# Re-spacing block 0's front steps among the projection tiles, and moving the sample-token spread and row-index selection into the last block's expert loop

A Trainium2 kernel in raw Bass, reviewed for correctness before it was run.

## The reference

~~~python
import jax, jax.numpy as jnp
from jax import lax
import numpy as np
D_MODEL = 1024
BATCH = 1
SEQ = 1024
DEPTH = 1
DEC_BATCH = 8
DEC_SEQ = 1
PAST_LEN = 1024
PAGE_SIZE = 128
D_MIX = D_MODEL
RET_HEADS = 4
RET_DK = 128
RET_DV = 128
RET_QK_WIDTH = RET_HEADS * RET_DK
RET_WIDTH = RET_HEADS * RET_DV
RET_CHUNK = 128
ROPE_BASE = 10000.0
SWA_Q_HEADS = 8
SWA_KV_HEADS = 2
SWA_HD = 64
SWA_GROUP = SWA_Q_HEADS // SWA_KV_HEADS
SWA_WIDTH = SWA_Q_HEADS * SWA_HD
SWA_KV_WIDTH = SWA_KV_HEADS * SWA_HD
WINDOW = 128
SWA_BLOCK = WINDOW
IN_WIDTHS = (RET_QK_WIDTH, RET_QK_WIDTH, RET_WIDTH, RET_WIDTH, SWA_WIDTH, SWA_KV_WIDTH, SWA_KV_WIDTH)
D_IN = sum(IN_WIDTHS)
IN_SPLITS = tuple(int(v) for v in np.cumsum(IN_WIDTHS)[:-1])
PEER_HEADS = 8
PEER_N_KEYS = 128
PEER_N_EXPERTS = PEER_N_KEYS * PEER_N_KEYS
PEER_D_QUERY = 256
PEER_D_HALF = PEER_D_QUERY // 2
PEER_TOPK = 16
PEER_BLOCK = 128
RMS_EPS = 1e-6
kernel_name = "hymba_retention_swa_sink_peer_step"
def rms_norm(x, g):
    xf = x.astype(jnp.float32)
    y = xf * lax.rsqrt(jnp.mean(xf * xf, axis=-1, keepdims=True) + RMS_EPS)
    return (y * g.astype(jnp.float32)).astype(x.dtype)
def rotate_pairs(x, pos):
    half = x.shape[-1] // 2
    inv = 1.0 / (ROPE_BASE ** jnp.linspace(0.0, 1.0, half, dtype=jnp.float32))
    ang = pos.astype(jnp.float32)[:, None] * inv[None, :]
    cos = jnp.cos(ang)[:, None, :].astype(x.dtype)
    sin = jnp.sin(ang)[:, None, :].astype(x.dtype)
    xr = x.reshape(*x.shape[:-1], half, 2)
    x1, x2 = xr[..., 0], xr[..., 1]
    return jnp.stack([x1 * cos - x2 * sin, x1 * sin + x2 * cos], axis=-1).reshape(x.shape)
def project_in(xn, w_in, pos):
    b, l, _ = xn.shape
    qr, kr, vr, gr, qs, ks, vs = jnp.split(xn @ w_in, IN_SPLITS, axis=-1)
    qr = rotate_pairs(qr.reshape(b, l, RET_HEADS, RET_DK), pos)
    kr = rotate_pairs(kr.reshape(b, l, RET_HEADS, RET_DK), pos) * (RET_DK ** -0.5)
    vr = vr.reshape(b, l, RET_HEADS, RET_DV)
    qs = qs.reshape(b, l, SWA_Q_HEADS, SWA_HD)
    ks = ks.reshape(b, l, SWA_KV_HEADS, SWA_HD)
    vs = vs.reshape(b, l, SWA_KV_HEADS, SWA_HD)
    return qr, kr, vr, gr, qs, ks, vs
def ret_log_decay():
    return jnp.log(1.0 - 2.0 ** (-5.0 - jnp.arange(RET_HEADS, dtype=jnp.float32)))
def retention_chunk(q, k, v, state):
    L = q.shape[1]
    lg = ret_log_decay()
    t = jnp.arange(L, dtype=jnp.float32)
    diff = t[:, None] - t[None, :]
    causal = diff >= 0
    dmask = jnp.where(causal[None], jnp.exp(jnp.where(causal, diff, 0.0)[None] * lg[:, None, None]), 0.0)
    scores = jnp.einsum('blhd,bmhd->bhlm', q, k) * dmask.astype(q.dtype)[None]
    o = jnp.einsum('bhlm,bmhe->blhe', scores, v)
    q_decay = jnp.exp((t + 1.0)[:, None] * lg[None, :]).astype(q.dtype)
    o = o + jnp.einsum('blhd,bhde->blhe', q, state) * q_decay[None, :, :, None]
    k_decay = jnp.exp((L - 1.0 - t)[:, None] * lg[None, :]).astype(q.dtype)
    new_state = (state * jnp.exp(L * lg).astype(q.dtype)[None, :, None, None]
                 + jnp.einsum('blhd,blhe->bhde', k * k_decay[None, :, :, None], v))
    return o, new_state
def retention_prompt(q, k, v):
    b, s = q.shape[0], q.shape[1]
    nc = s // RET_CHUNK
    to_chunks = lambda a: jnp.moveaxis(a.reshape(b, nc, RET_CHUNK, *a.shape[2:]), 1, 0)
    s0 = jnp.zeros((b, RET_HEADS, RET_DK, RET_DV), v.dtype)
    def step(st, qkv):
        o, st = retention_chunk(qkv[0], qkv[1], qkv[2], st)
        return st, o
    s_final, o = lax.scan(step, s0, (to_chunks(q), to_chunks(k), to_chunks(v)))
    return jnp.moveaxis(o, 0, 1).reshape(b, s, RET_HEADS, RET_DV), s_final
def retention_output(o, g):
    of = o.astype(jnp.float32)
    of = of * lax.rsqrt(jnp.mean(of * of, axis=-1, keepdims=True) + RMS_EPS)
    o = of.astype(o.dtype).reshape(*o.shape[:2], RET_WIDTH)
    return o * jax.nn.silu(g)
def sink_attention(q, k, v, q_pos, k_pos, sinks):
    qg = q.reshape(*q.shape[:-2], SWA_KV_HEADS, SWA_GROUP, SWA_HD)
    s = jnp.einsum('...qkgd,...skd->...kgqs', qg, k).astype(jnp.float32) * (SWA_HD ** -0.5)
    rel = q_pos[..., :, None] - k_pos[..., None, :]
    mask = (rel >= 0) & (rel < WINDOW) & (k_pos[..., None, :] >= 0)
    s = jnp.where(mask[..., None, None, :, :], s, -jnp.inf)
    sink = sinks.astype(jnp.float32).reshape(SWA_KV_HEADS, SWA_GROUP, 1, 1)
    m = jnp.maximum(jnp.max(s, axis=-1, keepdims=True), sink)
    p = jnp.exp(s - m)
    p = p / (jnp.sum(p, axis=-1, keepdims=True) + jnp.exp(sink - m))
    o = jnp.einsum('...kgqs,...skd->...qkgd', p.astype(v.dtype), v)
    return o.reshape(*q.shape[:-2], SWA_WIDTH)
def swa_prompt(q, k, v, sinks):
    b, s = q.shape[0], q.shape[1]
    nb = s // SWA_BLOCK
    qb = q.reshape(b, nb, SWA_BLOCK, SWA_Q_HEADS, SWA_HD)
    kb = k.reshape(b, nb, SWA_BLOCK, SWA_KV_HEADS, SWA_HD)
    vb = v.reshape(b, nb, SWA_BLOCK, SWA_KV_HEADS, SWA_HD)
    prev = lambda a: jnp.concatenate([jnp.zeros_like(a[:, :1]), a[:, :-1]], axis=1)
    kk = jnp.concatenate([prev(kb), kb], axis=2)
    vv = jnp.concatenate([prev(vb), vb], axis=2)
    pos_b = jnp.arange(s, dtype=jnp.int32).reshape(nb, SWA_BLOCK)
    k_pos = jnp.concatenate([pos_b - SWA_BLOCK, pos_b], axis=1)
    o = sink_attention(qb, kk, vv, pos_b, k_pos, sinks)
    return o.reshape(b, s, SWA_WIDTH)
def peer_block(xt, peer_w_q, peer_sub_keys, peer_u, peer_v):
    t = xt.shape[0]
    q = (xt @ peer_w_q).reshape(t, PEER_HEADS, 2, PEER_D_HALF)
    s = jnp.einsum('thcd,hcnd->thcn', q, peer_sub_keys).astype(jnp.float32)
    sv, si = lax.top_k(s, PEER_TOPK)
    cand = sv[..., 0, :, None] + sv[..., 1, None, :]
    cand_idx = si[..., 0, :, None] * PEER_N_KEYS + si[..., 1, None, :]
    best, sel = lax.top_k(cand.reshape(t, PEER_HEADS, PEER_TOPK * PEER_TOPK), PEER_TOPK)
    idx = jnp.take_along_axis(cand_idx.reshape(t, PEER_HEADS, PEER_TOPK * PEER_TOPK), sel, axis=-1)
    gates = jax.nn.softmax(best, axis=-1).astype(xt.dtype)
    h = jnp.einsum('thkd,td->thk', peer_u[idx], xt)
    a = jax.nn.gelu(h, approximate=False) * gates
    return jnp.einsum('thk,thkd->td', a, peer_v[idx])
def peer_ffn(x, peer_w_q, peer_sub_keys, peer_u, peer_v):
    shape = x.shape
    xt = x.reshape(-1, shape[-1])
    t = xt.shape[0]
    nb = -(-t // PEER_BLOCK)
    xt = jnp.pad(xt, ((0, nb * PEER_BLOCK - t), (0, 0))).reshape(nb, PEER_BLOCK, shape[-1])
    out = lax.map(lambda xb: peer_block(xb, peer_w_q, peer_sub_keys, peer_u, peer_v), xt)
    return out.reshape(-1, shape[-1])[:t].reshape(shape)
def finish_layer(x, o_ret, g_ret, o_swa, w_out, norm2_g, peer_w_q, peer_sub_keys, peer_u, peer_v, final_g):
    h = x + jnp.concatenate([retention_output(o_ret, g_ret), o_swa], axis=-1) @ w_out
    h = h + peer_ffn(rms_norm(h, norm2_g), peer_w_q, peer_sub_keys, peer_u, peer_v)
    return rms_norm(h, final_g)
def setup_inputs(seed: int = 0) -> dict:
    key = jax.random.key(seed)
    ks = jax.random.split(key, 15)
    f = jnp.float32
    nrm = lambda k, shp, sc: jax.random.normal(k, shp, f) * sc
    return {
        "x_prompt": nrm(ks[0], (BATCH, SEQ, D_MODEL), 1.0),
        "x_sample": nrm(ks[1], (DEC_BATCH, DEC_SEQ, D_MODEL), 1.0),
        "state_ret": nrm(ks[2], (DEC_BATCH, RET_HEADS, RET_DK, RET_DV), 1.0),
        "cache_swa_k": nrm(ks[3], (DEC_BATCH, WINDOW, SWA_KV_HEADS, SWA_HD), 1.0),
        "cache_swa_v": nrm(ks[4], (DEC_BATCH, WINDOW, SWA_KV_HEADS, SWA_HD), 1.0),
        "norm1_g": 1.0 + nrm(ks[5], (D_MODEL,), 0.02),
        "w_in": nrm(ks[6], (D_MODEL, D_IN), D_MODEL ** -0.5),
        "swa_sinks": nrm(ks[7], (SWA_Q_HEADS,), 0.5),
        "w_out": nrm(ks[8], (D_MIX, D_MODEL), D_MIX ** -0.5),
        "norm2_g": 1.0 + nrm(ks[9], (D_MODEL,), 0.02),
        "peer_w_q": nrm(ks[10], (D_MODEL, PEER_HEADS * PEER_D_QUERY), D_MODEL ** -0.5),
        "peer_sub_keys": nrm(ks[11], (PEER_HEADS, 2, PEER_N_KEYS, PEER_D_HALF), PEER_D_HALF ** -0.5),
        "peer_u": nrm(ks[12], (PEER_N_EXPERTS, D_MODEL), D_MODEL ** -0.5),
        "peer_v": nrm(ks[13], (PEER_N_EXPERTS, D_MODEL), PEER_HEADS ** -0.5),
        "final_g": 1.0 + nrm(ks[14], (D_MODEL,), 0.02),
    }
def reference(x_prompt, x_sample, state_ret, cache_swa_k, cache_swa_v, norm1_g, w_in, swa_sinks,
              w_out, norm2_g, peer_w_q, peer_sub_keys, peer_u, peer_v, final_g):
    y_p = x_prompt
    y_s = x_sample
    for _ in range(DEPTH):
        s_len = y_p.shape[1]
        pos_p = jnp.arange(s_len, dtype=jnp.int32)
        qr, kr, vr, gr, qs, ks, vs = project_in(rms_norm(y_p, norm1_g), w_in, pos_p)
        o_ret, state_ret_p = retention_prompt(qr, kr, vr)
        o_swa = swa_prompt(qs, ks, vs, swa_sinks)
        swa_k_p = ks[:, -WINDOW:]
        swa_v_p = vs[:, -WINDOW:]
        y_p = finish_layer(y_p, o_ret, gr, o_swa, w_out, norm2_g, peer_w_q, peer_sub_keys,
                           peer_u, peer_v, final_g)
        d_len = y_s.shape[1]
        pos_s = PAST_LEN + jnp.arange(d_len, dtype=jnp.int32)
        qr, kr, vr, gr, qs, ks, vs = project_in(rms_norm(y_s, norm1_g), w_in, pos_s)
        o_ret, state_ret_s = retention_chunk(qr, kr, vr, state_ret.astype(vr.dtype))
        kk = jnp.concatenate([cache_swa_k.astype(ks.dtype), ks], axis=1)
        vv = jnp.concatenate([cache_swa_v.astype(vs.dtype), vs], axis=1)
        k_pos = jnp.concatenate([PAST_LEN - WINDOW + jnp.arange(WINDOW, dtype=jnp.int32), pos_s])
        o_swa = sink_attention(qs, kk, vv, pos_s, k_pos, swa_sinks)
        swa_k_s = kk[:, -WINDOW:]
        swa_v_s = vv[:, -WINDOW:]
        y_s = finish_layer(y_s, o_ret, gr, o_swa, w_out, norm2_g, peer_w_q, peer_sub_keys,
                           peer_u, peer_v, final_g)
    return (y_p, y_s, state_ret_p, swa_k_p, swa_v_p, state_ret_s, swa_k_s, swa_v_s)
_drawn_inputs = setup_inputs
def setup_inputs(seed=0):
    import zlib
    import numpy as np
    out = dict(_drawn_inputs(seed))
    spreads = {}
    factors = {'swa_sinks': 30.469, 'final_g': 8.122}
    for name, (base, spread) in spreads.items():
        noise = np.random.default_rng([zlib.crc32(name.encode()), seed]).standard_normal(out[name].shape)
        drawn = base * np.exp(spread * noise) if base else spread * noise
        out[name] = __import__('jax').numpy.asarray(drawn.astype(out[name].dtype))
    for name, factor in factors.items():
        out[name] = (out[name] * factor).astype(out[name].dtype)
    return out
~~~

## The kernel before

This version passed the check below.

Parts that the change does not touch are left out, as marked.

~~~python
from contextlib import ExitStack
import numpy as np
import concourse.bass as bass
from concourse import mybir
F32 = mybir.dt.float32
U32 = mybir.dt.uint32
ALU = mybir.AluOpType
ACT = mybir.ActivationFunctionType
AX = mybir.AxisListType.X
P = 128
D = 1024
KC = D // P
SEQ = 1024
NB = SEQ // P
NS = 8
NTOK = SEQ + NS
RH, HD = 4, 128
QH, KVH, SD = 8, 2, 64
GRP = QH // KVH
D_IN = 4 * RH * HD + QH * SD + 2 * KVH * SD
C_Q, C_K, C_V, C_G = 0, 512, 1024, 1536
C_QS, C_KS, C_VS = 2048, 2560, 2688
C_MIX = C_G
PH, TK, NK = 8, 16, 128
NHC = 2 * PH
NSC = NHC * NK
SLOTS = PH * TK
HALF = SLOTS // 2
RING = 8
ROWW = 2 * D
GROUPS = SLOTS // RING
PAIR = 2
PAIRS = RING // PAIR
NCH = 8
CW = D_IN // NCH
BANKS = 4
STG = 4
TILES = NB + 1
FIRST = 2 * NCH
REST = (NB - 1) * NCH
EPS = 1e-6
K_SCALE = HD ** -0.5
S_SCALE = SD ** -0.5
LOG_DECAY = np.log(1.0 - 2.0 ** (-5.0 - np.arange(RH)))
STEP_DECAY = [float(v) for v in np.exp(LOG_DECAY)]
BLOCK_DECAY = [float(v) for v in np.exp(P * LOG_DECAY)]
MASKED = -1e30
TAKEN = -3.0e38
class Steps:
    def __init__(self, eng, sem):
        self.eng, self.sem, self.n, self.base = eng, sem, 0, 0
    def did(self, ins):
        self.n += 1
        ins.then_inc(self.sem, 1)
    def sync(self):
        self.eng.wait_ge(self.sem, self.base + self.n)
    def enter(self, turn, per):
        self.first, self.per = self.n, per
        self.base = turn * per
    def leave(self, turns):
        assert self.n - self.first == self.per, (self.n - self.first, self.per)
        self.base, self.n = 0, self.first + turns * self.per
def hold(eng, sem, count):
    eng.wait_ge(sem, count)
    eng.nop(nofuse=True)
def build(nc, A, out):
    ctx = ExitStack()
    with ctx:
        def sb(name, shape, dt=F32):
            return ctx.enter_context(nc.sbuf_tensor(name, shape, dt))
        def sem(name):
            return ctx.enter_context(nc.semaphore(name))
        ring = sb("ring", [P, RING * ROWW])
        keyw = sb("keyw", [P, KC, NSC])
        wo = sb("wo", [P, KC, D])
        proj = sb("proj", [P, D_IN])
        work = sb("work", [P, 2 * D])
        h = sb("h", [P, D])
        x2g = sb("x2g", [P, D])
        g2b = sb("g2b", [P, D])
        gfb = sb("gfb", [P, D])
        qsT = sb("qsT", [P, 512])
        kTb = sb("kTb", [P, 2 * P])
        vprev = sb("vprev", [P, P])
        state = sb("state", [P, RH, HD])
        dmaskT = sb("dmaskT", [P, RH, P])
        wmask = sb("wmask", [P, 2 * P])
        ident = sb("ident", [P, P])
        idx = sb("idx", [P, SLOTS], U32)
        gates = sb("gates", [P, SLOTS])
        idxg = sb("idxg", [P, SLOTS], U32)
        gateg = sb("gateg", [P, SLOTS])
# ... lines 93 to 95 left out
        ps = ctx.enter_context(nc.psum_tensor("ps", [P, 8, 512], F32))
        acc = ps[:, 0:2, :].rearrange("p a b -> p (a b)")
        F = [ps[:, 2 + i, :] for i in range(6)]
        def FF(a, b):
            return ps[:, 2 + a:2 + b, :].rearrange("p a b -> p (a b)")
        row_u = [ring[:, r * ROWW:r * ROWW + D] for r in range(RING)]
        row_v = [ring[:, r * ROWW + D:(r + 1) * ROWW] for r in range(RING)]
        row = [ring[:, r * ROWW:(r + 1) * ROWW] for r in range(RING)]
        x2, xT = work[:, 0:D], work[:, D:2 * D]
        rope = qsT[:, 0:256]
        at = [0]
        def cols(n):
            at[0] += n
            return small[:, at[0] - n:at[0]]
        g1c, qdec, kdec, sinkb, iota16 = cols(8), cols(4), cols(4), cols(8), cols(16)
        ssq, rstd, mx, nmx, rs, es, rden = cols(4), cols(4), cols(8), cols(8), cols(8), cols(8), cols(8)
# ... lines 112 to 118 left out
        def part(n):
            o1[0] += n
            return ring[:, o1[0] - n:o1[0]]
        xTrest = part(KC * (NB - 1) * P).rearrange("p (k t) -> p k t", k=KC)
        wbuf = [part(KC * CW).rearrange("p (k n) -> p k n", k=KC) for _ in range(2)]
# ... lines 124 to 141 left out
        def token_rows(n):
            return NS if n == 1 else P
        def tokens_T(n, k):
            if n < 2:
                return xTfirst[:, k, n * P:n * P + token_rows(n)]
            return xTrest[:, k, (n - 2) * P:(n - 1) * P]
        ld_first, ld_const, ld_skT = sem("ld_first"), sem("ld_const"), sem("ld_skT")
# ... lines 149 to 180 left out
        proj_d = nc.dram_tensor("proj_scratch", [NTOK, D_IN], F32).ap()
# ... lines 182 to 186 left out
        N_CONST = 8 + NS
# ... lines 188 to 191 left out
        def _(sp):
# ... lines 193 to 197 left out
            def load_w(n):
                if n >= 2:
                    sp.wait_ge(pj_mm, 2 * (n - 1) if n - 2 < NCH else FIRST + (NB - 1) * (n - 1 - NCH))
                c = n % NCH
                sp.dma_start(wbuf[n % 2], w_in_v[:, :, c * CW:(c + 1) * CW]).then_inc(ld_w[n % 2], 16)
# ... lines 203 to 280 left out
            def load_columns(b):
                sp.dma_start(proj[:], proj_d[bass.ds(b * P, P), :]).then_inc(ld_proj, 16)
                sp.dma_start(rope, A["c_rope"][bass.ds(b * P, P), :]).then_inc(ld_proj, 16)
            def load_residual(b):
                sp.wait_ge(residual_in, b)
                sp.dma_start(h[:], x_p[bass.ds(b * P, P), :]).then_inc(ld_res, 16)
            def store_y(b):
                sp.wait_ge(y_ready, b + 1)
                sp.dma_start(y_p[bass.ds(b * P, P), :], xT).then_inc(st_y, 16)
            sp.wait_ge(topk_done, 2)
            load_columns(1)
# ... lines 292 to 302 left out
            sp.dma_start(out[2][0].rearrange("h d e -> d h e"), state[:]).then_inc(st_misc, 16)
            sp.dma_start(qsT[0:NS, 0:P], A["c_spread"]).then_inc(sm["sel"], 16)
            sp.dma_start(qsT[:, P:2 * P + NS], A["c_pick"]).then_inc(sm["sel"], 16)
            sp.wait_ge(y_ready, NB)
            sp.dma_start(y_p[(NB - 1) * P:NB * P, :], xT).then_inc(st_y, 16)
            sp.wait_ge(y_ready, NB + 1)
            sp.dma_start(y_s, work[0:NS, 0:D]).then_inc(st_y, 16)
# ... lines 310 to 312 left out
        def _(pool):
# ... lines 314 to 319 left out
            with pool.Fori(0, NB) as b:
                for half in range(2):
                    hold(pool, topk_done, b * 2 + (half + 1))
                    own = slice(half * HALF, (half + 1) * HALF)
                    nc.gpsimd.tensor_copy(idxg[:, own], idx[:, own]).then_inc(idx_taken, 1)
                    hold(pool, idx_taken, b * 2 + (half + 1))
                    with pool.Fori(0, PH // 2) as hd:
                        for part_ in range(2):
# ... lines 328 to 332 left out
                            for r in range(RING):
                                hold(pool, used, b * SLOTS + hd * TK + (half * HALF + c0 + r + 1))
                                fetch(r, c0 + r)
            pool.wait_ge(sm["idx8"], 1)
            for hd in range(PH):
                hold(pool, used, NB * SLOTS + hd + 1)
# ... lines 339 to 342 left out
        def _(pe):
# ... lines 344 to 394 left out
            SA, SB = F[0], F[1]
            sq = sT[:, 64:96].rearrange("p (i s) -> p i s", i=GRP)
            def sample(step):
                if step == 2:
                    pe.wait_ge(sm["roped"], 1)
# ... lines 400 to 462 left out
            def transposes(b):
# ... lines 464 to 467 left out
                for j in range(4):
                    T(F[2][:, j * P:(j + 1) * P], proj[:, C_QS + j * P:C_QS + (j + 1) * P])
                T(F[3][:, 0:P], proj[:, C_KS:C_VS]).then_inc(qsT_mm, 1)
            def retention_scores(b):
                pe.wait_ge(qkT_out, b + 1)
# ... lines 473 to 490 left out
            def window_scores(b):
                pe.wait_ge(mixr_ready, b + 1)
                for j in range(KVH):
                    for i in range(GRP):
                        bank = F[2 + 2 * j + i // 2]
                        mm = nc.tensor.matmul(bank[:, i % 2 * 256:i % 2 * 256 + 256],
                                              qsT[j * SD:(j + 1) * SD, i * P:(i + 1) * P],
                                              kTb[j * SD:(j + 1) * SD, :], start=True, stop=True)
                mm.then_inc(sw_mm, 1)
# ... lines 500 to 506 left out
            def window_values(b):
                pe.wait_ge(pT_out, b * 2 + 2)
                for j in range(KVH):
                    for i in range(GRP):
                        o = F[4][:, (j * GRP + i) * SD:(j * GRP + i + 1) * SD]
                        pT = work[:, j * D + i * 256:j * D + (i + 1) * 256]
                        nc.tensor.matmul(o, pT[:, 0:P], vprev[:, j * SD:(j + 1) * SD], start=True, stop=False)
                        mm = nc.tensor.matmul(o, pT[:, P:2 * P], proj[:, C_VS + j * SD:C_VS + (j + 1) * SD],
                                              start=False, stop=True)
                mm.then_inc(sw_o, 1)
            def mix_transposes(b):
                pe.wait_ge(mixs_ready, b + 1)
                for k in range(KC):
                    t = T(FF(0, 2)[:, k * P:(k + 1) * P], proj[:, C_MIX + k * P:C_MIX + (k + 1) * P])
                t.then_inc(mixT_mm, 1)
            def output_projection(b, n, rows=P):
                if rows == P and n == 0:
                    pe.wait_ge(mixT_out, b + 1)
                for k in range(KC):
                    lhsT = xT[:, k * P:(k + 1) * P] if rows == P else mixTs[:, k * NS:(k + 1) * NS]
                    mm = nc.tensor.matmul(F[2 + n][0:rows, :], lhsT, wo[:, k, n * 512:(n + 1) * 512],
                                          start=(k == 0), stop=(k == KC - 1))
                mm.then_inc(o_mm, 1)
            def token_transposes2(b, rows=P):
                pe.wait_ge(x2_ready, b + 1)
                for k in range(KC):
                    t = T(FF(0, 2)[:, k * P:k * P + rows], x2[0:rows, k * P:(k + 1) * P], rows)
                t.then_inc(x2T_mm, 1)
            def key_scores(b, n, rows=P):
                if n == 0:
                    pe.wait_ge(x2T_out, b + 1)
                for k in range(KC):
                    mm = nc.tensor.matmul(F[2 + n][0:rows, :], xT[:, k * P:k * P + rows],
                                          keyw[:, k, n * 512:(n + 1) * 512],
                                          start=(k == 0), stop=(k == KC - 1))
                mm.then_inc(sc_mm, 1)
            def front_mid(step, b, rows=P):
                if step == 9:
                    output_projection(b, 1, rows)
                elif step == 11:
                    key_scores(b, 1, rows)
                elif step == 12:
                    key_scores(b, 3, rows)
            def front(step, b, rows=P):
                if step == 1:
                    transposes(b)
                elif step == 2:
                    retention_scores(b)
                elif step == 3:
                    retention_values(b)
                elif step == 4:
                    window_scores(b)
                elif step == 5:
                    window_transposes(b)
                elif step == 6:
                    window_values(b)
                elif step == 7:
                    mix_transposes(b)
                elif step == 8:
                    output_projection(b, 0, rows)
                elif step == 9:
                    token_transposes2(b, rows)
                elif step == 10:
                    key_scores(b, 0, rows)
                elif step == 11:
                    key_scores(b, 2, rows)
            def add_residual(b):
                for n in range(2):
                    mm = nc.tensor.matmul(acc[:, n * 512:(n + 1) * 512], ident[:], h[:, n * 512:(n + 1) * 512],
                                          start=True, stop=False, skip_group_check=True)
                mm.then_inc(residual_in, 1)
            def add_experts(b, g, pairs=range(PAIRS)):
                for p in pairs:
                    pe.wait_ge(diags, b * (GROUPS * PAIRS) + (g * PAIRS + p + 1))
                    for r in range(p * PAIR, (p + 1) * PAIR):
                        for n in range(2):
                            mm = nc.tensor.matmul(acc[:, n * 512:(n + 1) * 512], row_u[r][:, 0:P],
                                                  row_v[r][:, n * 512:(n + 1) * 512],
                                                  start=False, stop=False, skip_group_check=True)
                        mm.then_inc(used, 1)
            pe.wait_ge(zeroed, 1)
            pe.wait_ge(keyw_out, 2 * NHC + 2)
            for q in range(REST):
                project_rest(q)
                place = (q + 1) // 2 if q % 2 else 0
                sample(place)
                if place == 9:
                    pe.wait_ge(sm["vb_used"], NS)
                if place - SAMPLE_STEPS == 8:
                    pe.wait_ge(ld_wo, 16)
                if place:
                    front_mid(place - SAMPLE_STEPS, 0)
                    front(place - SAMPLE_STEPS, 0)
            pe.wait_ge(pj_out, FIRST + REST)
            add_residual(0)
            add_experts(0, 0)
            with pe.Fori(0, NB - 1) as b:
                for g in range(1, GROUPS):
                    add_experts(b, g, range(0, 2))
                    front_mid(g, b + 1)
                    add_experts(b, g, range(2, PAIRS))
                    front(g, b + 1)
                pe.wait_ge(acc_out, b + 1)
                add_residual(b + 1)
                add_experts(b + 1, 0)
            for g in range(1, GROUPS):
                add_experts(NB - 1, g, range(0, 2))
                if g >= SAMPLE_STEP:
                    front_mid(g + 8 - SAMPLE_STEP, NB, NS)
                add_experts(NB - 1, g, range(2, PAIRS))
                if g >= SAMPLE_STEP:
                    front(g + 8 - SAMPLE_STEP, NB, NS)
            pe.wait_ge(sm["spread"], 1)
            pe.wait_ge(sm["sel"], 32)
            spread = qsT[0:NS, 0:P]
            for n in range(2):
                nc.tensor.matmul(F[n], spread, x2[0:NS, n * 512:(n + 1) * 512], start=True, stop=True)
            nc.tensor.matmul(F[2][:, 0:P], spread, xT[0:NS, 0:P], start=True, stop=True)
            nc.tensor.matmul(F[2][:, P:2 * P], spread, gates[0:NS, :], start=True, stop=True
                             ).then_inc(sm["rowsx"], 1)
            pe.wait_ge(acc_out, NB)
            for n in range(2):
                mm = nc.tensor.matmul(acc[0:NS, n * 512:(n + 1) * 512], ident[0:NS, 0:NS],
                                      h[0:NS, n * 512:(n + 1) * 512], start=True, stop=False, skip_group_check=True)
            mm.then_inc(residual_in, 1)
            for p in range(PAIRS):
                pe.wait_ge(diags, NB * GROUPS * PAIRS + p + 1)
                for r in range(p * PAIR, (p + 1) * PAIR):
                    for n in range(2):
                        mm = nc.tensor.matmul(acc[0:NS, n * 512:(n + 1) * 512], row_u[r][:, 0:NS],
                                              row_v[r][:, n * 512:(n + 1) * 512],
                                              start=False, stop=(r == RING - 1), skip_group_check=True)
                    mm.then_inc(used, 1)
        @block.scalar
        def _(act):
            me = Steps(act, act_steps)
            def copy(o, i, **kw_):
                return nc.scalar.activation(o, i, ACT.Copy, **kw_)
            roots = Steps(act, root_in)
            def root(o):
                roots.n += 1
                roots.sync()
                nc.scalar.activation(o, o, ACT.Sqrt).then_inc(root_out, 1)
            def tokens_in(n):
                act.wait_ge(xn_T, n + 1)
                for k in range(KC):
                    ins = copy(tokens_T(n, k), acc[:, k * P:k * P + token_rows(n)], scale=g1c[:, k:k + 1])
                ins.then_inc(xn_out, 1)
            def first_out(c, n):
                tile = 2 * c + n
                act.wait_ge(pj_mm, tile + 1)
                dst, rows = (proj, projs)[n], token_rows(n)
                copy(dst[0:rows, c * CW:(c + 1) * CW], F[tile % BANKS][0:rows, 0:CW]).then_inc(pj_out, 1)
            def rest_out(q):
                act.wait_ge(pj_mm, FIRST + q + 1)
                if q >= STG:
# ... lines 663 to 675 left out
            for c in range(NCH):
# ... lines 677 to 683 left out
                keyw_out_(2 * c + 1)
            def sample(step):
                if step == 2:
                    act.wait_ge(sm["qT"], 1)
# ... lines 688 to 718 left out
            def transposes_out(b):
                act.wait_ge(qkT_mm, b + 1)
                copy(xT, FF(0, 2)).then_inc(qkT_out, 1)
                act.wait_ge(qsT_mm, b + 1)
                me.did(copy(kTb[:, 0:P], kTb[:, P:2 * P]))
                me.sync()
                me.did(copy(kTb[:, P:2 * P], F[3][:, 0:P]))
                copy(qsT[:], F[2]).then_inc(qsT_out, 1)
            def silu(b):
                act.wait_ge(ret_mm, b + 1)
                nc.scalar.activation(x2[:, 0:512], proj[:, C_G:C_G + 512], ACT.Silu).then_inc(silu_ready, 1)
                root(rstd)
            def window_exp(b):
# ... lines 732 to 740 left out
            def mix_out(b):
                act.wait_ge(sw_o, b + 1)
                copy(vprev[:], proj[:, C_VS:D_IN])
                act.wait_ge(mixT_mm, b + 1)
                copy(xT, FF(0, 2)).then_inc(mixT_out, 1)
            def tokens_out(b, rows=P):
                act.wait_ge(x2T_mm, b + 1)
                src, dst = FF(0, 2), xT
                if rows < P:
                    src = src.rearrange("p (k t) -> p k t", k=KC)[:, :, 0:rows]
                    dst = dst.rearrange("p (k t) -> p k t", k=KC)[:, :, 0:rows]
                copy(dst, src).then_inc(x2T_out, 1)
            def scores_out(b, half, rows=P):
                act.wait_ge(sc_mm, b * 4 + (2 * half + 2))
                copy(proj[0:rows, half * D:(half + 1) * D], FF(2 + 2 * half, 4 + 2 * half)[0:rows, :]
                     ).then_inc(sc_out, 1)
            def gates_exp(b, half, rows=P):
                act.wait_ge(best_shift, b * 2 + (half + 1))
                part_ = gates[0:rows, half * HALF:(half + 1) * HALF]
                nc.scalar.activation(part_, part_, ACT.Exp).then_inc(best_exp, 1)
            def front(step, b, rows=P):
                if step == 2:
                    transposes_out(b)
                elif step == 4:
                    silu(b)
                elif step == 5:
                    window_exp(b)
                elif step == 6:
                    probs_out(b)
                elif step == 8 and rows == P:
                    mix_out(b)
                elif step == 9:
                    root(hs2[0:rows, :])
                elif step == 10:
                    tokens_out(b, rows)
                elif step == 11:
                    scores_out(b, 0, rows)
                elif step == 12:
                    scores_out(b, 1, rows)
                elif step in (13, 15):
                    gates_exp(b, step // 15, rows)
            def expert_gelus(b, g):
                for p in range(PAIRS):
                    act.wait_ge(dots, b * (GROUPS * PAIRS) + (g * PAIRS + p + 1))
                    nc.scalar.activation(gel[:, p * PAIR:(p + 1) * PAIR], dot[:, p * PAIR:(p + 1) * PAIR],
                                         ACT.Gelu).then_inc(gelus, 1)
            def sum_out(b):
                act.wait_ge(topk_done, b * 2 + 4)
                act.nop(nofuse=True)
                act.wait_ge(used, b * SLOTS + (SLOTS + RING))
                copy(xT, acc).then_inc(acc_out, 1)
            for q in range(REST):
                rest_out(q)
                place = (q + 1) // 2 if q % 2 else 0
                sample(place)
                front(place - SAMPLE_STEPS, 0)
            expert_gelus(0, 0)
            with act.Fori(0, NB - 1) as b:
                me.enter(b, 2 + QH)
                roots.enter(b, 3)
                for g in range(1, GROUPS):
                    expert_gelus(b, g)
                    front(g, b + 1)
                sum_out(b)
                expert_gelus(b + 1, 0)
                root(fs2)
                me.leave(NB - 1)
                roots.leave(NB - 1)
            for g in range(1, GROUPS):
                expert_gelus(NB - 1, g)
                if g >= SAMPLE_STEP:
                    front(g + 8 - SAMPLE_STEP, NB, NS)
            act.wait_ge(sm["rowsx"], 1)
            sum_out(NB - 1)
            root(fs2)
            expert_gelus(NB, 0)
            root(fs2[0:NS, :])
        @block.vector
        def _(v):
            me, roots = Steps(v, dve_steps), Steps(v, root_out)
            tt = nc.vector.tensor_tensor
            stt = nc.vector.scalar_tensor_tensor
            ts = nc.vector.tensor_scalar
            def tell(sem_, n=1):
                v.nop(nofuse=True).then_inc(sem_, n)
            me.did(nc.vector.memset(state[:], 0.0))
            me.did(nc.vector.memset(kTb[:], 0.0))
            me.did(nc.vector.memset(vprev[:], 0.0))
            me.sync()
            tell(zeroed, 1)
            tell(used, RING)
            tell(keyw_out, 2)
            def root(o, i, scale):
                ts(o, i, scale, EPS, ALU.mult, ALU.add).then_inc(root_in, 1)
                roots.n += 1
                roots.sync()
# ... lines 837 to 846 left out
            def rotate(rows, pj, rp, temp):
# ... lines 848 to 850 left out
                for n, (half, trig) in enumerate(((0, 0), (1, 1), (0, 1), (1, 0))):
                    for c in range(2):
                        me.did(tt(t1[:, n, c], qk4[:, c, :, :, half],
                                  tab[:, c, trig, :].rearrange("p (a d) -> p a d", a=1).to_broadcast([rows, RH, 64]),
                                  ALU.mult))
                me.sync()
                for half, (a, b_, op) in enumerate(((0, 1, ALU.subtract), (2, 3, ALU.add))):
                    for c in range(2):
                        me.did(tt(qk4[:, c, :, :, half], t1[:, a, c], t1[:, b_, c], op))
                me.sync()
            def gated_norm(rows, pj, o, sq, silu, sums, root_, silu_sem, count):
                ov = o.rearrange("p (h e) -> p h e", h=RH)
                me.did(tt(sq, o, o, ALU.mult))
                me.sync()
                me.did(nc.vector.tensor_reduce(sums[0:rows, :], sq.rearrange("p (h e) -> p h e", h=RH), AX, ALU.add))
                me.sync()
                root(root_[0:rows, :], sums[0:rows, :], 1.0 / HD)
                me.did(tt(ov, ov, root_[0:rows, :].rearrange("p (h a) -> p h a", a=1).to_broadcast([rows, RH, HD]),
                          ALU.mult))
                v.wait_ge(silu_sem, count)
                v.nop(nofuse=True)
                me.sync()
                return tt(pj[0:rows, C_MIX:C_MIX + 512], o, silu, ALU.mult)
            prod, o_s = h[0:NS, 512:1024], h[0:NS, 0:512]
            def sample(step):
                if step == 1:
                    v.wait_ge(sm["columns"], 16)
# ... lines 878 to 884 left out
                    tell(sm["roped"])
                    me.did(tt(prod, projs[0:NS, C_Q:C_Q + 512], projs[0:NS, C_K:C_K + 512], ALU.mult))
                    me.sync()
                    me.did(nc.vector.tensor_reduce(qk[0:NS, :], prod.rearrange("p (h e) -> p h e", h=RH), AX,
                                                   ALU.add))
                    me.sync()
                elif step == 5:
# ... lines 892 to 942 left out
            def decay_scores(b):
                v.wait_ge(st_mm, b + 1)
                tt(x2[:, 0:512], F[0], dmaskT[:].rearrange("p h m -> p (h m)"), ALU.mult).then_inc(stm_ready, 1)
            def retention_out(b):
                v.wait_ge(ret_mm, b + 1)
# ... lines 948 to 1000 left out
            HH = PH // 2
# ... lines 1002 to 1032 left out
            def choose(b, half, rows=P):
# ... lines 1034 to 1041 left out
                g3 = gates[0:rows, half * HALF:(half + 1) * HALF].rearrange("p (h k) -> p h k", h=HH)
                tt(g3, b3, b3[:, :, 0:1].to_broadcast([rows, HH, TK]), ALU.subtract).then_inc(best_shift, 1)
                me.sync()
                me.did(nc.vector.tensor_copy(abf[0:rows], abu))
                me.sync()
            def number(b, half, rows=P):
# ... lines 1048 to 1067 left out
                if not isinstance(b, int) or b > 0:
                    v.wait_ge(idx_taken, b * 2)
                me.did(nc.vector.tensor_copy(idx[0:rows, half * HALF:(half + 1) * HALF], num))
                me.did(nc.vector.tensor_reduce(ssum[0:rows, 0:HH], g3, AX, ALU.add))
                me.sync()
                me.did(nc.vector.reciprocal(srec[0:rows, 0:HH], ssum[0:rows, 0:HH]))
                me.sync()
                tt(g3, g3, srec[0:rows, 0:HH].rearrange("p (h a) -> p h a", a=1).to_broadcast([rows, HH, TK]),
                   ALU.mult).then_inc(topk_done, 1)
            def front(step, b, mask, rows=P):
                if step == 1:
                    rotation(b)
# ... lines 1080 to 1089 left out
                elif step in (13, 15):
                    number(b, step // 15, rows)
            def front_mid(step, b, rows=P):
                if step in (12, 14):
                    if step == 14:
# ... lines 1095 to 1098 left out
            def take_over(b):
                v.wait_ge(topk_done, b * 2 + 2)
                if not isinstance(b, int) or b > 0:
                    v.nop(nofuse=True)
                    v.wait_ge(diags, b * (GROUPS * PAIRS))
                me.did(nc.vector.tensor_copy(x2g[:], x2))
                me.did(nc.vector.tensor_copy(gateg[:], gates[:]))
                me.sync()
            def expert_dots(b, g, pairs=range(PAIRS)):
# ... lines 1108 to 1121 left out
            def block_out(b):
                v.wait_ge(acc_out, b + 1)
                me.did(stt(x2, xT, 1.0, xT, ALU.mult, ALU.mult, accum_out=fs1))
                me.sync()
                root(fs2, fs1, 1.0 / D)
                stt(xT, xT, fs2, gfb[:], ALU.mult, ALU.mult).then_inc(y_ready, 1)
            for step in range(1, SAMPLE_STEPS + 1):
                sample(step)
            for step in range(1, GROUPS):
                front_mid(step, 0)
                front(step, 0, mask0)
            for q in st_pj:
                v.wait_ge(q, 16 * REST // STG)
            v.wait_ge(ld_gf, 16)
            take_over(0)
            expert_dots(0, 0)
            with v.Fori(0, NB - 1) as b:
                me.enter(b, STEPS_PER_BLOCK)
                roots.enter(b, 3)
                for g in range(1, GROUPS):
                    if g in (12, 13, 14, 15):
                        expert_dots(b, g, range(0, 2))
                        front_mid(g, b + 1)
                        expert_dots(b, g, range(2, PAIRS))
                    else:
                        expert_dots(b, g)
                    front(g, b + 1, wmask[:])
                take_over(b + 1)
                expert_dots(b + 1, 0)
                block_out(b)
                me.leave(NB - 1)
                roots.leave(NB - 1)
            for g in range(1, GROUPS):
                if g + 8 - SAMPLE_STEP in (12, 13, 14, 15):
                    expert_dots(NB - 1, g, range(0, 2))
                    front_mid(g + 8 - SAMPLE_STEP, NB, NS)
                    expert_dots(NB - 1, g, range(2, PAIRS))
                else:
                    expert_dots(NB - 1, g)
                if g >= SAMPLE_STEP:
                    front(g + 8 - SAMPLE_STEP, NB, None, NS)
                if g + 8 - SAMPLE_STEP == 15:
                    v.wait_ge(topk_done, NB * 2 + 2)
                    nc.vector.tensor_copy(xT[0:NS, 0:P], numbers[0:NS, :]).then_inc(sm["spread"], 1)
            v.wait_ge(sm["rowsx"], 1)
            xr = x2g[:]
            me.did(nc.vector.tensor_copy(xr, FF(0, 2)))
            pick = qsT[:, P:2 * P]
            both = proj[:, 0:2 * P]
            for n in range(2):
                me.did(tt(both[:, n * P:(n + 1) * P], F[2][:, n * P:(n + 1) * P], pick, ALU.mult))
            me.sync()
            me.did(nc.vector.tensor_reduce(proj[:, 256:256 + 2 * PH],
                                           both.rearrange("p (n k) -> p n k", k=TK), AX, ALU.add))
            me.sync()
            nc.vector.tensor_copy(idx[:, 0:PH], proj[:, 256:256 + PH]).then_inc(sm["idx8"], 1)
            block_out(NB - 1)
            v.wait_ge(sm["idx8"], 1)
            for p in range(PAIRS):
                for r in range(p * PAIR, (p + 1) * PAIR):
                    v.wait_ge(ld_row[r], NB * GROUPS * 16 + 16)
                    ins = stt(row_u[r], row_u[r], 1.0, xr, ALU.mult, ALU.mult, accum_out=dot[:, r:r + 1])
                ins.then_inc(dots, 1)
            own = qsT[:, 2 * P:2 * P + NS]
            for p in range(PAIRS):
                v.wait_ge(gelus, NB * GROUPS * PAIRS + p + 1)
                for r in range(p * PAIR, (p + 1) * PAIR):
                    ins = ts(row_u[r][:, 0:NS], own, gel[:, r:r + 1], proj[:, 256 + PH + r:257 + PH + r],
                             ALU.mult, ALU.mult)
                ins.then_inc(diags, 1)
            v.wait_ge(used, NB * SLOTS + 2 * RING)
            ys = work[0:NS, 0:D]
            me.did(nc.vector.tensor_copy(ys, acc[0:NS, :]))
            me.sync()
            me.did(stt(row_u[0][0:NS, :], ys, 1.0, ys, ALU.mult, ALU.mult, accum_out=fs1[0:NS, :]))
            me.sync()
            root(fs2[0:NS, :], fs1[0:NS, :], 1.0 / D)
            stt(ys, ys, fs2[0:NS, :], gfb[0:NS, :], ALU.mult, ALU.mult).then_inc(y_ready, 1)
SAMPLE_STEPS = 8
SAMPLE_STEP = 4
STEPS_PER_BLOCK = 203
_INS = ["x_prompt", "x_sample", "state_ret", "cache_swa_k", "cache_swa_v", "norm1_g", "swa_sinks", "w_out",
        "norm2_g", "final_g"]
_OUTS = [(1, SEQ, D), (NS, 1, D), (1, RH, HD, HD), (1, P, KVH, SD), (1, P, KVH, SD), (NS, RH, HD, HD),
         (NS, P, KVH, SD), (NS, P, KVH, SD)]
def constants():
    f = np.float32
    half = HD // 2
    inv = (f(1.0) / (f(10000.0) ** np.linspace(0.0, 1.0, half, dtype=f))).astype(f)
    pos = np.concatenate([np.arange(SEQ), np.full(NS, SEQ)]).astype(f)
    ang = (pos[:, None] * inv[None, :]).astype(f).astype(np.float64)
    cos, sin = np.cos(ang), np.sin(ang)
    t = np.arange(P)
    diff = t[None, :] - t[:, None]
    dmask = np.where(diff[:, None, :] >= 0, np.exp(np.maximum(diff, 0)[:, None, :] * LOG_DECAY[None, :, None]), 0.0)
    prev = np.where(t[None, :] > t[:, None], 0.0, MASKED)
    cur = np.where(t[None, :] <= t[:, None], 0.0, MASKED)
    s8, p16 = np.arange(NS), t // TK
    pick = np.tile(t[:, None] % TK == np.arange(TK)[None, :], (1, PH))
    out = {
        "c_rope": np.concatenate([cos, sin, cos * K_SCALE, sin * K_SCALE], 1),
        "c_ident": np.eye(P),
        "c_dmaskT": dmask.reshape(P, RH * P),
        "c_qdec": np.exp((t[:, None] + 1.0) * LOG_DECAY[None, :]),
        "c_kdec": np.exp((P - 1.0 - t[:, None]) * LOG_DECAY[None, :]),
        "c_iota": np.tile(np.arange(TK), (P, 1)),
        "c_wmask": np.concatenate([prev, cur], 1),
        "c_wmask0": np.concatenate([np.full((P, P), MASKED), cur], 1),
        "c_sel8": np.repeat(np.eye(NS), P, axis=1),
        "c_spread": (s8[:, None] == p16[None, :]),
        "c_pick": np.concatenate([pick, p16[:, None] == s8[None, :]], 1),
    }
    return {k: np.ascontiguousarray(v.astype(f)) for k, v in out.items()}
def kernel(**inputs):
    import concourse.bacc as _bacc
    from concourse.bass_utils import run_bass_kernel_spmd as _run
# ... lines 1238 to 1247 left out
    args = {n: nc.dram_tensor("in_" + n, a.shape, mybir.dt.from_np(a.dtype), kind="ExternalInput").ap()
            for n, a in arrays.items()}
    outs = [nc.dram_tensor(f"out_{i}", shape, F32, kind="ExternalOutput").ap() for i, shape in enumerate(_OUTS)]
    build(nc, args, outs)
    r = _run(nc, [{"in_" + n: a for n, a in arrays.items()}], core_ids=[0])
    return tuple(r.results[0][f"out_{i}"] for i in range(len(_OUTS)))
~~~

## The change

The prologue should interleave block 0's fifteen front steps with the remaining projection tiles using an explicit table, `FRONT_AT`, in place of one step every two tiles. At the tail, the sample tokens' spread matmuls and the extraction of their expert numbers and gates move into the last block's group loop. The indices are then ready early, and the Pool engine can prefetch the sample expert rows as soon as ring rows come free. The copy of the spread token vectors into `x2g` stays after the loop, because the last groups still read `x2g`.

~~~diff
--- before.py
+++ after.py
@@ -45,8 +45,11 @@
 STEP_DECAY = [float(v) for v in np.exp(LOG_DECAY)]
 BLOCK_DECAY = [float(v) for v in np.exp(P * LOG_DECAY)]
 MASKED = -1e30
 TAKEN = -3.0e38
+def steps_after(tiles):
+    return (tiles // 2 if tiles % 2 == 0 and tiles <= 2 * SAMPLE_STEPS else 0,
+            FRONT_AT.index(tiles) + 1 if tiles in FRONT_AT else 0)
 class Steps:
     def __init__(self, eng, sem):
         self.eng, self.sem, self.n, self.base = eng, sem, 0, 0
     def did(self, ins):
@@ -583,21 +586,29 @@
                             mm = nc.tensor.matmul(acc[:, n * 512:(n + 1) * 512], row_u[r][:, 0:P],
                                                   row_v[r][:, n * 512:(n + 1) * 512],
                                                   start=False, stop=False, skip_group_check=True)
                         mm.then_inc(used, 1)
+            def spread_samples():
+                pe.wait_ge(sm["spread"], 1)
+                pe.wait_ge(sm["sel"], 32)
+                spread = qsT[0:NS, 0:P]
+                for n in range(2):
+                    nc.tensor.matmul(F[n], spread, x2[0:NS, n * 512:(n + 1) * 512], start=True, stop=True)
+                nc.tensor.matmul(F[2][:, 0:P], spread, xT[0:NS, 0:P], start=True, stop=True)
+                nc.tensor.matmul(F[2][:, P:2 * P], spread, gates[0:NS, :], start=True, stop=True
+                                 ).then_inc(sm["rowsx"], 1)
             pe.wait_ge(zeroed, 1)
             pe.wait_ge(keyw_out, 2 * NHC + 2)
             for q in range(REST):
                 project_rest(q)
-                place = (q + 1) // 2 if q % 2 else 0
-                sample(place)
-                if place == 9:
+                sample_step, step = steps_after(q + 1)
+                sample(sample_step)
+                if step == 1:
                     pe.wait_ge(sm["vb_used"], NS)
-                if place - SAMPLE_STEPS == 8:
+                elif step == 8:
                     pe.wait_ge(ld_wo, 16)
-                if place:
-                    front_mid(place - SAMPLE_STEPS, 0)
-                    front(place - SAMPLE_STEPS, 0)
+                front_mid(step, 0)
+                front(step, 0)
             pe.wait_ge(pj_out, FIRST + REST)
             add_residual(0)
             add_experts(0, 0)
             with pe.Fori(0, NB - 1) as b:
@@ -615,16 +626,10 @@
                     front_mid(g + 8 - SAMPLE_STEP, NB, NS)
                 add_experts(NB - 1, g, range(2, PAIRS))
                 if g >= SAMPLE_STEP:
                     front(g + 8 - SAMPLE_STEP, NB, NS)
-            pe.wait_ge(sm["spread"], 1)
-            pe.wait_ge(sm["sel"], 32)
-            spread = qsT[0:NS, 0:P]
-            for n in range(2):
-                nc.tensor.matmul(F[n], spread, x2[0:NS, n * 512:(n + 1) * 512], start=True, stop=True)
-            nc.tensor.matmul(F[2][:, 0:P], spread, xT[0:NS, 0:P], start=True, stop=True)
-            nc.tensor.matmul(F[2][:, P:2 * P], spread, gates[0:NS, :], start=True, stop=True
-                             ).then_inc(sm["rowsx"], 1)
+                if g == SPREAD_STEP:
+                    spread_samples()
             pe.wait_ge(acc_out, NB)
             for n in range(2):
                 mm = nc.tensor.matmul(acc[0:NS, n * 512:(n + 1) * 512], ident[0:NS, 0:NS],
                                       h[0:NS, n * 512:(n + 1) * 512], start=True, stop=False, skip_group_check=True)
@@ -790,11 +795,11 @@
                 act.wait_ge(used, b * SLOTS + (SLOTS + RING))
                 copy(xT, acc).then_inc(acc_out, 1)
             for q in range(REST):
                 rest_out(q)
-                place = (q + 1) // 2 if q % 2 else 0
-                sample(place)
-                front(place - SAMPLE_STEPS, 0)
+                sample_step, step = steps_after(q + 1)
+                sample(sample_step)
+                front(step, 0)
             expert_gelus(0, 0)
             with act.Fori(0, NB - 1) as b:
                 me.enter(b, 2 + QH)
                 roots.enter(b, 3)
@@ -1162,20 +1167,23 @@
                     front(g + 8 - SAMPLE_STEP, NB, None, NS)
                 if g + 8 - SAMPLE_STEP == 15:
                     v.wait_ge(topk_done, NB * 2 + 2)
                     nc.vector.tensor_copy(xT[0:NS, 0:P], numbers[0:NS, :]).then_inc(sm["spread"], 1)
-            v.wait_ge(sm["rowsx"], 1)
+                if g == SPREAD_STEP + 1:
+                    v.wait_ge(sm["rowsx"], 1)
+                    pick = qsT[:, P:2 * P]
+                    both = proj[:, 0:2 * P]
+                    for n in range(2):
+                        me.did(tt(both[:, n * P:(n + 1) * P], F[2][:, n * P:(n + 1) * P], pick, ALU.mult))
+                    me.sync()
+                    me.did(nc.vector.tensor_reduce(proj[:, 256:256 + 2 * PH],
+                                                   both.rearrange("p (n k) -> p n k", k=TK), AX, ALU.add))
+                    me.sync()
+                    v.wait_ge(idx_taken, 2 * NB)
+                    nc.vector.tensor_copy(idx[:, 0:PH], proj[:, 256:256 + PH]).then_inc(sm["idx8"], 1)
             xr = x2g[:]
             me.did(nc.vector.tensor_copy(xr, FF(0, 2)))
-            pick = qsT[:, P:2 * P]
-            both = proj[:, 0:2 * P]
-            for n in range(2):
-                me.did(tt(both[:, n * P:(n + 1) * P], F[2][:, n * P:(n + 1) * P], pick, ALU.mult))
             me.sync()
-            me.did(nc.vector.tensor_reduce(proj[:, 256:256 + 2 * PH],
-                                           both.rearrange("p (n k) -> p n k", k=TK), AX, ALU.add))
-            me.sync()
-            nc.vector.tensor_copy(idx[:, 0:PH], proj[:, 256:256 + PH]).then_inc(sm["idx8"], 1)
             block_out(NB - 1)
             v.wait_ge(sm["idx8"], 1)
             for p in range(PAIRS):
                 for r in range(p * PAIR, (p + 1) * PAIR):
@@ -1197,8 +1205,10 @@
             me.sync()
             root(fs2[0:NS, :], fs1[0:NS, :], 1.0 / D)
             stt(ys, ys, fs2[0:NS, :], gfb[0:NS, :], ALU.mult, ALU.mult).then_inc(y_ready, 1)
 SAMPLE_STEPS = 8
+FRONT_AT = (18, 20, 22, 25, 28, 31, 33, 36, 38, 41, 43, 45, 48, 50, 55)
+SPREAD_STEP = 12
 SAMPLE_STEP = 4
 STEPS_PER_BLOCK = 203
 _INS = ["x_prompt", "x_sample", "state_ret", "cache_swa_k", "cache_swa_v", "norm1_g", "swa_sinks", "w_out",
         "norm2_g", "final_g"]
~~~

## The check

The check is the build for the chip, then a run in the instruction-level simulator with its race detector on. The run must end, and the outputs must be finite and agree with the reference within bounds. The ways it can end:

A. it passes
B. a data race: two accesses to the same memory (SBUF, PSUM or DRAM) that nothing orders, a PSUM bank conflict among them
C. a semaphore race: a wait that different increments can meet, or an increment or clear that is not ordered with a wait and can change what the wait sees
D. deadlock or hang: instructions wait on each other for ever, whether the build finds the cycle, the simulator stops, or the run times out
E. NaN or inf turns up in an output or on the way
F. wrong values: finite, but they differ from the reference by more than the check allows
G. a read of memory that was never written or still holds another tile's data, or an access out of bounds
H. the build refuses the kernel: no space, an operand or instruction that the hardware rules do not allow, or a check of the builder such as low-precision accumulation
I. the chip stops the program with an error

## The review, before the run

**Early spread on TensorE (riskiest for PSUM).** `front` runs step g+4, so the sample's step 15 falls at g=11. There DVE waits `topk_done` ≥ 2·NB+2, writes `xT[0:NS, 0:P]` and increments `spread`. PE emits `spread_samples()` at the end of g=12 and writes F[0], F[1] and F[2]. Steps 16 to 19 match no branch, so nothing else writes those banks during g=12..15. Earlier readers (`tokens_out`, `scores_out`) precede `spread` through `sc_out` and `topk_done`. Expert accumulation uses the `acc` banks, so its `has_written` bits are not cleared.

**Inputs of the spread.** `x2` and `xT` are next overwritten by `sum_out(NB-1)` and `block_out(NB-1)`. ACT still has `act.wait_ge(sm["rowsx"], 1)` before the first, and DVE waits for `acc_out` before the second. Safe.

**Cycle at g=12/13.** PE needs DVE's g=11 and `sel` ≥ 32. DVE's wait at g=13 needs PE's g=12. Fetches for group 13 need `used` from group 12, which PE raises before the spread. SP issues the `sel` DMAs before `sp.wait_ge(y_ready, NB)`. The old program already excluded any earlier SP wait on `rowsx` or `acc_out` NB. No cycle is visible.

**`x2g` reuse.** The old `rowsx` wait followed group 15, so it also proved that the last dots had read `x2g`. Now `me.did(nc.vector.tensor_copy(xr, FF(0, 2)))` has no such wait. Group 15's diagonals need `gelus`, ACT raises `gelus` only after `dots`, and `dots` rides on the instructions that read `x2g`. The body of `expert_dots` is hidden. However, no diagonal of group 15 is emitted after the loop, so its final `gelus` wait must lie inside. `gateg`, which would need `diags`, is not rewritten.

**`idx`.** Columns 0..7 are overwritten at g=13 while Pool is still in its last trip. Pool's loop takes `idx` into `idxg`, and `v.wait_ge(idx_taken, 2 * NB)` covers both takes of block NB-1. The second take comes after slots 0..63 are fetched, which needs slot 55 used (group 6). The wait is therefore met long before g=13.

**Ring prefetch.** `hold(pool, used, NB * SLOTS + hd + 1)` now does real work. With 8 initial credits, hd=0 needs 1025−8 = 1017 slots used, meaning slot 1016, row 0 of group 15. Row r is refilled only after its own last use. `ld_row[r]` still has one fetch in flight, and the expected total NB·GROUPS·16+16 is unchanged.

**`proj` scratch.** Columns 0..271 are written at g=13. The sample scores held there were consumed before `topk_done`, and nothing rewrites the gates at columns 264..271 before the final diagonals. `me.sync()` separates product, reduce and copy. The changed `me` steps lie outside the Fori, so `STEPS_PER_BLOCK` stays right.

**Prologue schedule.** REST is 56. `FRONT_AT` has 15 increasing entries from 18 to 55, so every step runs once. `steps_after` gives sample steps 1..8 at tiles 2..16, as before. Step 0 matches no visible front branch. The `vb_used` and `ld_wo` waits remain at steps 1 and 8. PE and ACT use the same table, so their relative order of tiles and steps matches. `add_residual(0)` waits for `pj_out` ≥ FIRST+REST, which suggests the remaining tiles share `acc` rather than the F banks.

**Least trusted.** The hidden SP code around the projection stores deserves the least trust. If SP waits there for a front step before storing tile Q, ACT can run only STG=4 tiles ahead, and step 15 has moved from tile 46 to 55. If SP instead inferred a front step from `pj_out`, the later placement would weaken that order. No visible line does either. `sp.wait_ge(topk_done, 2)` appears after that region.

**Shapes, build and numerics.** Operands, dtypes and arithmetic are the same as before. The module-level names used by `steps_after` are defined before it is called.

Chances: A 80%, B 7%, C 2%, D 6%, E 1%, F 2%, G 1%, H 1%, I 0%.

Forecast: A.

## The result

The version passed the check.

## Which parts matter

Each of these was run through the same check:

- the change without its part at lines 619 to 626 (from `pe.wait_ge(sm["spread"], 1)`) of the kernel before: deadlocked ("DeadlockException: Deadlock detected! / simulate(): machine quiescent with 51 timeline(s) still parked — deadlock: /   core 0 I-2926: parked on DeviceAcquire { device: Engine { engine: PE, component: WAIT_STAGE }, role: OTHER, parts: DeviceParts { mask: 65535, mode: 0 } }")

## Why

**Order of the spread in the last block.** Three lines must stand in this order.
- DVE raises `spread` at g=11, because `g + 8 - SAMPLE_STEP == 15` gives 11.
- PE calls `spread_samples()` at the end of g=12.
- DVE waits for `rowsx` at g=13, under `if g == SPREAD_STEP + 1`.

PE at g=12 needs diagonals that DVE emits by g=12, `spread` from g=11 and `sel` from SP. `take_over` waits for `diags` at a block's full count before the next block's dots, which suggests that each group's diagonals come from its own `expert_dots` call, whose body is not printed. DVE's dots for group 13 need rows whose fetch needs `used` from group 12. PE raises those counts in `add_experts`, before the spread. Nothing points backwards.

**The run with a part left out.** Without the part at lines 619 to 626, the run deadlocks. That part is read here as both the deleted block and the inserted `if g == SPREAD_STEP:`, so the spread again follows PE's loop. In code order, DVE stops at g=13 on `rowsx`, before `expert_dots(NB-1, 14)`. PE reaches group 14 first and waits for `diags` ≥ 7·64 + 14·4 + 1 = 505. DVE emits that diagonal only after its `rowsx` wait, and PE raises `rowsx` only after its loop. Each waits for the other. The tool names a PE instruction parked on the wait stage and no semaphore, so this cycle is read from the code. DVE's early wait therefore needs PE's spread to move earlier as well. Waiting at g=11 on DVE, with PE unchanged, should close the same kind of cycle (not run).

**Inputs and banks of the spread.** It reads `x2`, `xT` and `gates` and writes F[0] to F[2]. In the sample front, steps 16 to 19 match no branch, so no front step writes those banks from g=12 through g=15. The expert sums use `acc`, in other banks. ACT still has `act.wait_ge(sm["rowsx"], 1)` before `sum_out(NB - 1)` overwrites `xT`. `sum_out` also waits for `used` at the block's full count, which PE now raises after the spread, so the read of `xT` has a second guard.

**`x2g`.** The copy `me.did(nc.vector.tensor_copy(xr, FF(0, 2)))` stays after the loop. Moved to g=13 with the rest, it would replace the tokens that groups 14 and 15 still need (not run). The old `rowsx` wait stood after group 15 and also covered those last reads. Now the chain is dots, then `gelus`, then the diagonals. The body of `expert_dots` is not printed, so that chain is inferred, and the race detector found nothing against it.

**`idx`.** The new `v.wait_ge(idx_taken, 2 * NB)` orders the write to `idx[:, 0:PH]` after Pool's sixteenth copy into `idxg`. That copy waits for `topk_done` ≥ 16, which DVE already met in block 7's `take_over`, and follows half 0's fetches, the last of which needs slot 55 used, in group 6. So the wait neither blocks for long nor closes a cycle. `number(NB, ...)` already makes DVE wait for `idx_taken` ≥ 2·NB at g=9 and g=11, so the new wait repeats an order that DVE already has.

**Early sample rows.** `hold(pool, used, NB * SLOTS + hd + 1)` asks for 1025 at hd=0. Less the 8 initial credits, that is 1017 slots used, so the last is slot 120 of block 7, row 0 of group 15. Each ring row is refilled only after its own last use.

**Prologue.** REST is 56. The table has 15 rising entries ending at 55, and sample steps still fall on tiles 2 to 16. PE and ACT call the same `steps_after`. An entry above 56 would drop a step, and a consumer of its semaphore would wait for ever (not run).

**Not settled.** No run isolates `FRONT_AT`, the `idx_taken` wait or the place of the `x2g` copy. Nothing shown says how much time is saved.

## On a chip

The pass says nothing of speed on a chip, where the gain from earlier fetches and re-spaced steps would have to be measured. As for PSUM collisions, the Trainium skill's page "PSUM — Partial Sum Buffer" says that engines clash on the same bank and quadrant, and the code has DVE read F banks while PE adds into the two `acc` banks. Nothing else about the chip is settled by what is shown.

## The review in hindsight

The forecast was right. The deciding step was the paragraph on a cycle: "DVE's wait at g=13 needs PE's g=12. Fetches for group 13 need `used` from group 12, which PE raises before the spread." It placed the producer and the waiter in code order on both engines. The run with PE's part left out deadlocks, as that order implies.

Two counts closed other doubts: slot 55 for the second take of `idx`, and slot 1016 for the first early fetch. The review also saw that the old `rowsx` wait had covered the last reads of `x2g`, and looked for what replaces it.

One support was soft: that `add_residual(0)` "suggests the remaining tiles share `acc`" is an inference and was marked as such. The review also did not note that `number(NB, ...)` already makes the `idx_taken` wait. No other flaw shows.

## What to carry to other kernels

When work that crosses engines moves earlier, move the producer and the waiter together, and write down for each loop trip what every engine must have finished. Here DVE's wait moved without PE's matmuls deadlocks. When a wait moves, list all that it ordered at its old place, not just the data it is named for, and find the line that orders each of those now.
